# A change to a kernel

A Trainium2 kernel in Tile. Each change is traced through the code before it is run; then its result is given, and at the end why.

## The inputs

From the reference program:

~~~python
D_MODEL = 1024
BATCH = 1
SEQ = 1024
DEPTH = 1
DEC_BATCH = 1
DEC_SEQ = 1024
PAST_LEN = 128
ATT_HEADS = 8
HEAD_DIM = 64
ATT_WIDTH = ATT_HEADS * HEAD_DIM
SSM_WIDTH = D_MODEL - ATT_WIDTH
SSM_GROUP_CH = 16
SSM_GROUPS = SSM_WIDTH // SSM_GROUP_CH
SSM_STATE = 64
MIX_WIDTH = ATT_WIDTH + SSM_WIDTH
IN_COLS = 3 * ATT_WIDTH + SSM_WIDTH
D_FF = 4 * D_MODEL
PLE_DIM = 256
NUM_BUCKETS = 32
REL_MAX_DISTANCE = 1024
DIL_WINDOWS = (128, 512, 2048)
DIL_RATES = (1, 4, 16)
DT_MIN = 0.001
DT_MAX = 0.1
RMS_EPS = 1e-6
NEG_INF = -1e30
kernel_name = 'hybrid_s5_dilated_attention_encoder'
_first_inputs = setup_inputs
_narrow_inputs = setup_inputs
~~~

The reference program's inputs, by name, type and shape:

~~~text
x_prompt: float32 [1, 1024, 1024]
x_sample: float32 [1, 1024, 1024]
p_prompt: float32 [1, 1, 1024, 256]
p_sample: float32 [1, 1, 1024, 256]
rel_bias: float32 [32, 8]
g_mix: float32 [1, 1024]
w_in: float32 [1, 1024, 2048]
ssm_a_re: float32 [1, 2, 32, 64]
ssm_a_im: float32 [1, 2, 32, 64]
ssm_log_dt: float32 [1, 2, 32]
ssm_b_re: float32 [1, 2, 32, 64, 16]
ssm_b_im: float32 [1, 2, 32, 64, 16]
ssm_c_re: float32 [1, 2, 32, 16, 64]
ssm_c_im: float32 [1, 2, 32, 16, 64]
ssm_d: float32 [1, 32, 16]
w_glu: float32 [1, 512, 512]
b_glu: float32 [1, 512]
g_att_out: float32 [1, 512]
g_ssm_out: float32 [1, 512]
w_out: float32 [1, 1024, 1024]
g_mlp: float32 [1, 1024]
w_mlp1: float32 [1, 1024, 4096]
w_mlp2: float32 [1, 4096, 1024]
g_ple: float32 [1, 1024]
w_ple_gate: float32 [1, 1024, 1024]
w_ple_proj: float32 [1, 256, 1024]
g_final: float32 [1024]
~~~

## The kernel

This version passes the check below. Parts that the changes do not touch are left out, as marked.

~~~python
import math
from contextlib import ExitStack
import concourse.bass as bass
import concourse.tile as tile
from concourse import mybir
from concourse._compat import with_exitstack
from concourse.masks import make_identity
F32 = mybir.dt.float32
F32R = mybir.dt.float32r
BF16 = mybir.dt.bfloat16
I32 = mybir.dt.int32
AF = mybir.ActivationFunctionType
ALU = mybir.AluOpType
PSUM = bass.MemoryType.PSUM
P = 128
S = 1024
D = 1024
NG = 32
NCK = 128
NEG = -1e30
def exp_accurate(nc, pool, out, z, n):
    MAGIC = 12582912.0
    k = pool.tile([P, n], F32, tag="ex_k", name="ex_k")
    r = pool.tile([P, n], F32, tag="ex_r", name="ex_r")
    q = pool.tile([P, n], F32, tag="ex_q", name="ex_q")
    ki = pool.tile([P, n], I32, tag="ex_i", name="ex_i")
    v = nc.vector
    v.tensor_scalar(r, z, -87.0, 88.0, op0=ALU.max, op1=ALU.min)
    v.tensor_scalar(k, r, 1.4426950408889634, MAGIC, op0=ALU.mult, op1=ALU.add)
    v.tensor_scalar(k, k, MAGIC, None, op0=ALU.subtract)
    v.scalar_tensor_tensor(r, k, -0.693359375, r, op0=ALU.mult, op1=ALU.add)
    v.scalar_tensor_tensor(r, k, 2.12194440054690583e-4, r, op0=ALU.mult, op1=ALU.add)
    v.tensor_scalar(q, r, 1.0 / 5040.0, None, op0=ALU.mult)
    for c in (1.0 / 720.0, 1.0 / 120.0, 1.0 / 24.0, 1.0 / 6.0, 0.5, 1.0):
        v.scalar_tensor_tensor(q, q, c, r, op0=ALU.add, op1=ALU.mult)
    v.tensor_scalar(k, k, 127.0, 8388608.0, op0=ALU.add, op1=ALU.mult)
    v.tensor_copy(ki, k)
    v.scalar_tensor_tensor(out, q, 1.0, ki.bitcast(F32), op0=ALU.add, op1=ALU.mult)
def cmul(eng, o_re, o_im, a_re, a_im, b_re, b_im, t1, t2):
    eng.tensor_tensor(t1, a_re, b_re, op=ALU.mult)
    eng.tensor_tensor(t2, a_im, b_im, op=ALU.mult)
    eng.tensor_tensor(o_re, t1, t2, op=ALU.subtract)
    eng.tensor_tensor(t1, a_re, b_im, op=ALU.mult)
    eng.tensor_tensor(t2, a_im, b_re, op=ALU.mult)
    eng.tensor_tensor(o_im, t1, t2, op=ALU.add)
def ssm_params(nc, c, pool, ps, ident, a_re, a_im, log_dt, b_re, b_im, c_re, c_im, d, mask16):
    v = nc.vector
    W = NG
    def t(name, shape=None):
        return pool.tile([P] + (shape or [W]), F32, tag=name, name=name)
    def keep(name, shape):
        return c.tile([P] + shape, F32, tag=name, name=name)
# ... lines 53 to 56 left out
    pst = ps.tile([P, 4, P], F32, tag="gp", name="p_ps")
# ... lines 58 to 79 left out
    MAGIC = 12582912.0
    C1, C2, C3 = 6.28125, 0.00193500518798828125, 3.0199159819e-07
    v.tensor_scalar(kk, af, 1.0 / (2.0 * math.pi), MAGIC, op0=ALU.mult, op1=ALU.add)
    v.tensor_scalar(kk, kk, MAGIC, None, op0=ALU.subtract)
    for cc in (C1, C2, C3):
        v.scalar_tensor_tensor(af, kk, -cc, af, op0=ALU.mult, op1=ALU.add)
    PI = 3.1415925
    v.tensor_scalar(af, af, -PI, PI, op0=ALU.max, op1=ALU.min)
    v.scalar_tensor_tensor(kk, af, -1.0, af, op0=ALU.mult, op1=ALU.max)
    v.tensor_scalar(kk, kk, -1.0, math.pi / 2, op0=ALU.mult, op1=ALU.add)
# ... lines 90 to 100 left out
        def b(x):
            return x[:, k:k + 1].to_broadcast([P, k, W])
# ... lines 103 to 113 left out
    v.reciprocal(inv, x1)
    v.tensor_scalar(am1, pw_re[:, 1], -1.0, None, op0=ALU.add)
    v.tensor_tensor(x1, am1, are, op=ALU.mult)
    v.tensor_tensor(x2, pw_im[:, 1], aim, op=ALU.mult)
# ... lines 118 to 138 left out
    def b8(x):
        return x.unsqueeze(2).to_broadcast([P, W, 8])
# ... lines 141 to 157 left out
class Ssm:
    def __init__(self, nc, tabs, pool, ps, pk, ident, b_re, b_im, c_re, c_im, d, mask16, u_scr, y_scr):
        self.nc, self.tabs, self.pool, self.ps, self.pk, self.ident = nc, tabs, pool, ps, pk, ident
        self.io = (b_re, b_im, c_re, c_im, d)
        self.mask16, self.u_scr, self.y_scr = mask16, u_scr, y_scr
        self.st = {}
    def t(self, name, shape, tag=None, bufs=1):
        return self.pool.tile([P] + shape, F32, tag=tag or name, name=name, bufs=bufs)
    def tables(self, b):
        t, g0 = self.t, 4 * b
        low, high = (x[:, :, g0:g0 + 4] for x in self.tabs[0:2])
        ec, es = t("s_ec", [4, 8, 16]), t("s_es", [4, 8, 16])
        y = t("s_y1", [2, 4, 8, 16], "s_r0")
        sh = [P, 4, 8, 16]
        h = [high[:, i].unsqueeze(3).to_broadcast(sh) for i in range(2)]
        w = [low[:, i].unsqueeze(2).to_broadcast(sh) for i in range(2)]
        cmul(self.nc.gpsimd, ec, es, h[0], h[1], w[0], w[1], y[:, 0], y[:, 1])
        self.st["e", b] = tuple(x.rearrange("p g h l -> p g (h l)") for x in (ec, es))
# ... lines 176 to 178 left out
        _, _, _, _, pwt_re, pwt_im, _, fre, fim = self.tabs
# ... lines 180 to 199 left out
    def head(self, b):
        nc, t, v, e, g0 = self.nc, self.t, self.nc.vector, self.nc.gpsimd, 4 * b
        rho = self.tabs[6]
        u, _, wt = self.st["in", b]
        ec, es = self.st["e", b]
        w = t("s_w", [2, 4, P])
        for i in range(2):
            pw = self.ps.tile([P, 4, P], F32, tag="gp", name="s_pw")
# ... lines 208 to 217 left out
        for g in range(0, 4, 2):
            for i, dst in enumerate((bre, bim)):
                pb = self.ps.tile([P, 2, 256], F32, tag="gp", name="s_pb")
# ... lines 221 to 223 left out
        C_, S_ = self.tb(ec), self.tb(es)
# ... lines 225 to 231 left out
        def flat(x):
            return x.rearrange("p a b -> p (a b)")
# ... lines 234 to 246 left out
    def q4(x):
        return x.rearrange("p g (q c) -> p g q c", q=2)
    @staticmethod
    def tb(x):
        return x.unsqueeze(2).to_broadcast([P, 4, 2, NCK])
    def outputs(self, b):
        nc, t, v, g0 = self.nc, self.t, self.nc.vector, 4 * b
        ps, ident = self.pk, self.ident
        _, _, c_re, c_im, d = self.io
        _, _, pv_re, pv_im, _, _, _, _, _ = self.tabs
# ... lines 257 to 265 left out
        pc = ps.tile([P, 4, P], F32, tag="gk", name="s_pc")
# ... lines 267 to 285 left out
        for dr in range(2):
            n = slice(64 * dr, 64 * dr + 64)
            pk = ps.tile([P, 4, P], F32, tag="gk", name="s_pk")
            for g in range(4):
                for x, vx in enumerate((vre, vim)):
                    nc.tensor.matmul(pk[0:16, g], bb[n, x, g],
                                     vx[n, g, 2 * dr:2 * dr + 8].rearrange("p s h -> p (s h)"), start=x == 0, stop=x == 1)
            pks.append(pk[0:16])
        kff = kf[0:16].rearrange("p g a b -> p g (a b)")
        nc.scalar.copy(kff[:, :, 0:128], pks[1])
# ... lines 296 to 301 left out
    def shifts(self, b):
        vre, vim, kf = self.st["out", b]
        tt = self.t("s_t", [4, P])
        for s in range(8):
            self.nc.sync.dma_start(out=tt[16 * s:16 * s + 16],
                                   in_=kf[0:16].rearrange("p g a b -> p g (a b)")[:, :, 16 * (7 - s):16 * (7 - s) + 128])
        self.st["out", b] = (vre, vim, tt)
    def back(self, b):
        e, v = self.nc.gpsimd, self.nc.vector
        ec, es = self.st["e", b]
        sre, bim, t1, sim = self.st["h", b]
        C_, S_, q4 = self.tb(ec), self.tb(es), self.q4
        x = self.t("s_x", [4, 256], "s_r0")
        e.tensor_tensor(q4(t1), q4(sre), C_, op=ALU.mult)
        v.tensor_tensor(q4(bim), q4(sim), C_, op=ALU.mult)
        e.tensor_tensor(q4(x), q4(sim), S_, op=ALU.mult)
        v.tensor_tensor(q4(sre), q4(sre), S_, op=ALU.mult)
        e.tensor_tensor(t1, t1, x, op=ALU.add)
        v.tensor_tensor(bim, bim, sre, op=ALU.subtract)
    def tail(self, b):
# ... lines 322 to 324 left out
        _, bim, t1, _ = self.st["h", b]
        y = t("s_y", [4, 256], "s_t2")
        for g in range(0, 4, 2):
            py = self.ps.tile([P, 2, 256], F32, tag="gp", name="s_py")
# ... lines 329 to 352 left out
def rstd_newton(nc, ss, n_feat, shape, tags, names):
    v = nc.vector
    a, r, q = (pl.tile([P] + shape, F32, tag=tag, name=names + x) for (pl, tag), x in zip(tags, "arq"))
    v.tensor_scalar(a, ss, 1.0 / n_feat, 1e-6, op0=ALU.mult, op1=ALU.add)
    v.tensor_scalar(r.bitcast(I32), a.bitcast(I32), -0.5, 1597463007.0, op0=ALU.mult, op1=ALU.add)
    for _ in range(3):
        if shape == [1]:
            v.scalar_tensor_tensor(q, r, a, r, op0=ALU.mult, op1=ALU.mult)
        else:
            v.tensor_tensor(q, r, r, op=ALU.mult)
            v.tensor_tensor(q, q, a, op=ALU.mult)
# ... lines 364 to 366 left out
class Act:
    def __init__(self, pool, halves=(0, 1)):
        self.pool = pool
        self.hi, self.lo = {}, {}
        for th in halves:
            self.half(th)
    def half(self, th):
        for kq in range(2):
            for d, n in ((self.hi, "h"), (self.lo, "l")):
                d[kq, th] = self.pool.tile([P, 4, 512], F32R, tag="act", name=f"act{n}{kq}{th}")
    def rhs(self, k, th):
        return self.hi[k // 4, th][:, k % 4], self.lo[k // 4, th][:, k % 4]
    def lhs(self, k, T):
        c = slice(P * (T % 4), P * (T % 4) + P)
        return self.hi[k // 4, T // 4][:, k % 4, c], self.lo[k // 4, T // 4][:, k % 4, c]
    def put(self, nc, kq, T, ps):
        c = slice(P * (T % 4), P * (T % 4) + P)
        hi, lo = self.hi[kq, T // 4][:, :, c], self.lo[kq, T // 4][:, :, c]
        nc.scalar.copy(hi, ps)
        return nc.vector.tensor_tensor(lo, ps, hi.bitcast(F32), op=ALU.subtract)
def mm3(nc, out, l, r, first, last):
    nc.tensor.matmul(out, l[0], r[0], start=first, stop=False)
    nc.tensor.matmul(out, l[1], r[0], start=False, stop=False)
    nc.tensor.matmul(out, l[0], r[1], start=False, stop=last)
class Weights:
    def __init__(self, nc, raw, pool, lo_eng):
        self.nc, self.raw, self.pool, self.lo_eng = nc, raw, pool, lo_eng
    def load(self, src, shape, eng=None):
        nc = self.nc
        eng = eng or self.lo_eng
        w = self.raw.tile([P] + shape, F32, tag="raw", name="wraw")
        hi = self.pool.tile([P] + shape, F32R, tag="wh", name="whi")
        lo = self.pool.tile([P] + shape, F32R, tag="wl", name="wlo")
        nc.sync.dma_start(out=w, in_=src)
        nc.scalar.copy(hi, w)
        eng.tensor_tensor(lo, w, hi.bitcast(F32), op=ALU.subtract)
        return hi, lo
    def cols(self, w, c0, nk=8, eng=None):
        return self.load(w[:, c0:c0 + P].rearrange("(k p) c -> p k c", p=P), [nk, P], eng)
    def rows(self, w, k0, c0, width=512):
        return self.load(w[P * k0:P * k0 + 2 * P, c0:c0 + width].rearrange("(k p) c -> p k c", p=P), [2, width])
def tok_rows(ap, T):
    return ap[P * T:P * T + P]
NL = 896
LOAD_AHEAD = 300
FIRST_AHEAD = 2500
FIRST_AT = 7
FINAL_AFTER = 0
U_DVE = (1, 3)
U_AT = {5: [(0, 1)], 3: [(4, 1)], 7: [(4, 0)]}
GLU_END = 4
ATT_AT = 5
GLU_AT = (1,3)
def bias_lines(nc, pool, ps, rel_bias, onehot, maskadd, lines):
    oh = pool.tile([P, NL], F32, name="oh")
    rb = pool.tile([P, P], F32, name="rb")
    ma = pool.tile([8, NL], F32, name="ma")
    ln = pool.tile([8, NL], F32, name="ln")
    nc.sync.dma_start(out=oh, in_=onehot)
    nc.sync.dma_start(out=ma, in_=maskadd)
    nc.vector.memset(rb, 0.0)
    nc.sync.dma_start(out=rb[0:32, 0:8], in_=rel_bias)
    for i in range(2):
        c = slice(448 * i, 448 * i + 448)
        pl = ps.tile([P, 448], F32, tag="gp", name="b_ps")
        nc.tensor.matmul(pl, rb, oh[:, c], start=True, stop=True)
        nc.vector.tensor_tensor(ln[:, c], pl[0:8], ma[:, c], op=ALU.add)
    nc.sync.dma_start(out=lines, in_=ln.unsqueeze(1).to_broadcast([8, P, NL]))
def rstd_rows(nc, small, srcs, n, junks):
    m = len(srcs)
    ss = small.tile([P, m], F32, tag="ss", name="ss")
    for i, src in enumerate(srcs):
        nc.scalar.activation(junks[i], src, AF.Square, accum_out=ss[:, i:i + 1])
    return rstd_newton(nc, ss, n, [m], [(small, "na"), (small, "nr"), (small, "nq")], "n")
def norm_to_act(nc, small, ps, tag, ident, act, T0, srcs, dsts, gbc, nk=8, junks=None):
    r = rstd_rows(nc, small, srcs, nk * P, junks or dsts)
    last = None
    for t, (src, dst) in enumerate(zip(srcs, dsts)):
        nc.vector.scalar_tensor_tensor(dst, src, r[:, t:t + 1], gbc, op0=ALU.mult, op1=ALU.mult)
        for kq in range(nk // 4):
            pt = ps.tile([P, 4, P], F32, tag=tag, name="n_ps")
            for i in range(4):
                k = 4 * kq + i
                nc.tensor.transpose(pt[:, i], dst[:, P * k:P * k + P], ident)
            last = act.put(nc, kq, T0 + t, pt)
    return last
class PhaseA:
    def __init__(self, nc, tc, ctx, early, g_mix, w_in, ident, scr):
        self.nc, self.w_in, self.ident, self.scr = nc, w_in, ident, scr
        self.wraw = early
        def pool(name, bufs, **k):
            return ctx.enter_context(tc.tile_pool(name=name, bufs=bufs, reuse_waits="tile", **k))
        self.actp = pool("Aa", 8)
        self.wp = pool("Aw", 5)
        self.zp = pool("Az", 3)
        self.sm = pool("As", 4)
        self.pg = pool("Ag", 3, space=PSUM)
        self.pp = pool("Agp", 2, space=PSUM)
        self.gbc = early.tile([P, 2, 640], F32, tag="bt", name="gmix", bufs=1).rearrange("p a b -> p (a b)")[:, 0:D]
        self.g_mix = g_mix
        self.last = None
        self.W = Weights(nc, self.wraw, self.wp, nc.vector)
    def norm(self, x, xp, groups=(4, 4), loads=()):
        nc = self.nc
        act = Act(self.actp)
        T = 0
        for gi, n in enumerate(groups):
            xts = []
            for t in range(n):
                xt = xp.tile([P, D], F32, tag="xt", name="xt")
                nc.sync.dma_start(out=xt, in_=tok_rows(x, T + t))
                xts.append(xt)
            if loads:
                loads[gi]()
            junks = [xp.tile([P, D], BF16, tag="junk", name="junk", bufs=1) for _ in range(n)]
            self.last = norm_to_act(nc, self.sm, self.pt, "tp", self.ident, act, T, xts, xts, self.gbc, 8, junks)
            T += n
        return act
    def moved(self, act, store):
        dr = self.scr["act"]
        tiles = [d[kq, th] for th in range(2) for d in (act.hi, act.lo) for kq in range(2)]
        for i, t in enumerate(tiles):
            t = t.bitcast(F32).rearrange("p k c -> p (k c)")
            if store:
                self.nc.sync.dma_start(out=dr[i], in_=t)
            else:
                self.nc.sync.dma_start(out=t, in_=dr[i])
        return act
    def wu(self, f, eng=None):
        return self.W.cols(self.w_in, 1536 + P * f, eng=eng)
    def fm(self, act, th, wb):
        o = self.pg.tile([P, 512], F32, tag="g", name="ag")
        for k in range(8):
            mm3(self.nc, o, (wb[0][:, k], wb[1][:, k]), act.rhs(k, th), k == 0, k == 7)
        return o
    def u(self, s, act, wbs):
        nc, scr = self.nc, self.scr
        for th in range(2):
            for f in range(4):
                o = self.fm(act, th, wbs[f])
                us = self.zp.tile([P, 8, 64], F32, tag="z", name="us")
                nc.scalar.copy(us, o.rearrange("p (c s) -> p s c", s=8))
                for g in range(8):
                    nc.sync.dma_start(out=scr["u"][8 * f + g, :, :, s, 64 * th:64 * th + 64].rearrange("s h c -> h s c"),
                                      in_=us[16 * g:16 * g + 16])
    def wqk(self, pp):
        return [(nm, i, 2 * pp + k, self.W.cols(self.w_in, 512 * i + P * (2 * pp + k)))
                for k in range(2) for i, nm in enumerate(("zq", "zk"))]
    def qk(self, s, act, between):
        nc, scr = self.nc, self.scr
        for pp in range(2):
            ws = self.wqk(pp)
            for th in range(2):
                between(2 * pp + th)
                c = slice(512 * th, 512 * th + 512)
                for nm, i, p, wb in ws:
                    o = self.fm(act, th, wb)
                    z = self.zp.tile([P, 2, 512], F32R, tag="z", name="z")
                    sc = 0.125 if i == 0 else 1.0
                    nc.scalar.activation(z[:, 0], o, AF.Copy, scale=sc)
                    nc.vector.scalar_tensor_tensor(z[:, 1], o, sc, z[:, 0].bitcast(F32), op0=ALU.mult, op1=ALU.subtract)
                    nc.sync.dma_start(out=scr[nm, s, p][:, :, c].rearrange("x p c -> p x c"), in_=z.bitcast(F32))
    def v(self, s, act, between=None):
        nc, scr = self.nc, self.scr
        wbs = [self.W.rows(self.w_in, 2 * i, 1024) for i in range(4)]
        for T in range(8):
            if between and T == 4:
                between()
            o = self.pg.tile([P, 512], F32, tag="g", name="ag")
            for k in range(8):
                wb = wbs[k // 2]
                mm3(nc, o, act.lhs(k, T), (wb[0][:, k % 2], wb[1][:, k % 2]), k == 0, k == 7)
            z = self.zp.tile([P, 2, 512], F32R, tag="z", name="zv")
# ... lines 540 to 548 left out
class PhaseB:
    def __init__(self, nc, tc, ctx, early, ident, scr):
        self.nc, self.tc, self.ident, self.scr = nc, tc, ident, scr
        self.early = early
        def pool(name, bufs, **k):
            return ctx.enter_context(tc.tile_pool(name=name, bufs=bufs, reuse_waits="tile", **k))
# ... lines 555 to 558 left out
        self.ap = pool("Ba", 1)
        self.sm = pool("Bsm", 2)
        self.np = pool("Bn", 5)
        self.ld.append(pool("Bl1", 1))
        self.ps_s = pool("Bps", 2, space=PSUM)
        self.ps_o = pool("Bpo", 1, space=PSUM)
# ... lines 565 to 567 left out
    def pair(self, s, p, n):
        nc, scr, ident = self.nc, self.scr, self.ident
# ... lines 570 to 572 left out
        def first(shape, dt, tag, name):
            if n % 2:
                return ld.tile(shape, dt, tag=name, name=name)
            return self.early.tile(shape, dt, tag=tag, name=name, bufs=3 if tag == "raw" else 1)
        with self.tc.high_priority(offset=FIRST_AHEAD if n == 0 else LOAD_AHEAD):
            for h in range(2):
                t = first([P, S], F32R, "raw", f"q{h}") if h == 0 else ld.tile([P, S], F32R, tag=f"q{h}", name=f"q{h}")
                r = slice(64 * h, 64 * h + 64)
                nc.sync.dma_start(out=t.bitcast(F32), in_=scr["zq", s, p][:, r])
                q.append(t)
                ks = []
                for hl in range(2):
                    t = first([P, S], F32R, "raw", f"k{h}{hl}") if h == 0 else ld.tile([P, S], F32R, tag=f"k{h}{hl}", name=f"k{h}{hl}")
                    nc.sync.dma_start(out=t.bitcast(F32), in_=scr["zk", s, p][hl, r].unsqueeze(0).to_broadcast([2, 64, S]))
                    ks.append(t)
                k.append(ks)
            for hl in range(2):
                zv = scr["zv", s][hl][:, P * p:P * p + P]
                a = ld.tile([P, 4, 2, P], F32R, tag=f"vc{hl}", name=f"vc{hl}")
                for r in range(4):
                    nc.sync.dma_start(out=a[:, r].bitcast(F32),
                                      in_=zv[64:1088].rearrange("(f m r) e -> r m f e", m=P, r=4)[r])
                vc.append(a)
                b = ld.tile([P, 9, P], F32R, tag=f"v64{hl}", name=f"v64{hl}")
                nc.sync.dma_start(out=b.bitcast(F32), in_=zv.rearrange("(j m) e -> m j e", m=P))
                v64.append(b)
            bt = first([P, 2, 640], F32, "bt", "bt")
            lines = scr["lines"]
            for h in range(2):
# ... lines 602 to 604 left out
        sta = self.sm.tile([P, 2, 2, 8], F32, tag="sta", name="sta")
        stb = self.sm.tile([P, 4, 2, 2, 2], F32, tag="stb", name="stb")
        ota = self.op.tile([P, S], F32, tag="ota", name="ota")
        otb = self.op.tile([P, S], F32, tag="otb", name="otb")
        for blk in range(8):
            isA, b = blk < 4, blk % 4
            po = self.ps_o.tile([P, 2, 256], F32, tag="po", name="po")
            for h in range(2):
                pss = self.ps_s.tile([P, 2, 256], F32, tag="ps", name="pss")
                sb = self.sp.tile([P, 2, 256], F32, tag="sb", name="sb")
                for u in range(2):
                    w = slice(0, 256)
                    if isA:
                        i = 2 * b + u
                        w = slice(64 if i == 0 else 0, 192 if i == 7 else 256)
                        ql = q[h][:, P * i:P * i + P]
                        kr = [k[h][hl][:, P * i - 64 + w.start:P * i - 64 + w.stop] for hl in range(2)]
                        bias = bt[:, h, w]
                        nm, dn = sta[:, 0, h, i:i + 1], sta[:, 1, h, i:i + 1]
                    else:
                        ql = q[h][:, 512 * u + b:512 * u + b + 509:4]
                        kr = [k[h][hl][:, b:S:4] for hl in range(2)]
# ... lines 627 to 632 left out
                    if w.stop < 256:
                        v.memset(sb[:, u, w.stop:256], 0.0)
                    v.tensor_tensor_reduce(out=sb[:, u, w], in0=pss[:, u, w], in1=bias, op0=ALU.add, op1=ALU.min,
                                           scale=-1.0, scalar=1e30, accum_out=nm)
                    nc.scalar.activation(sb[:, u, w], sb[:, u, w], AF.Exp, bias=nm, scale=-1.0, accum_out=dn)
                pt = self.ps_t.tile([P, 4, P], F32, tag="pt", name="pt")
                for u in range(2):
                    for kt in range(2):
                        slot = 2 * u + kt if isA else 2 * kt + u
                        nc.tensor.transpose(pt[:, slot], sb[:, u, P * kt:P * kt + P], ident)
                hi = self.ptp.tile([P, 4, P], F32R, tag="pth", name="pth")
                lo = self.ptp.tile([P, 4, P], F32R, tag="ptl", name="ptl")
                nc.scalar.copy(hi, pt)
                v.tensor_tensor(lo, pt, hi.bitcast(F32), op=ALU.subtract)
                out = po[:, h]
                if isA:
                    seq = [([x[:, 2 * b + 1] for x in v64], slice(1, 3), slice(0, 256)),
                           ([x[:, 2 * b] for x in v64], slice(0, 1), slice(0, 128)),
                           ([x[:, 2 * b + 2] for x in v64], slice(3, 4), slice(128, 256))]
                else:
                    seq = [([x[:, b, kt] for x in vc], slice(2 * kt, 2 * kt + 2), slice(0, 256)) for kt in range(2)]
                for n_, (hl, part) in enumerate(((0, hi), (1, hi), (0, lo))):
                    for m_, (vv, sl, oc) in enumerate(seq):
                        nc.tensor.matmul(out[:, oc], vv[hl], part[:, sl].rearrange("p a c -> p (a c)"),
                                         start=n_ + m_ == 0, stop=n_ == 2 and m_ == len(seq) - 1)
            for h in range(2):
                rows = slice(64 * h, 64 * h + 64)
                if isA:
                    nc.scalar.copy(ota[rows, 256 * b:256 * b + 256], po[rows, h])
                else:
                    nc.scalar.copy(otb[rows, b:S:4], po[rows, h])
        sd = scr["st", s, p]
        nc.sync.dma_start(out=sd, in_=stb.rearrange("p r k h f -> p (r k h f)"))
        sx = self.sm.tile([P, 4, 2, 2, 2], F32, tag="sx", name="sx")
        nc.sync.dma_start(out=sx.rearrange("p j k h f -> p j (k h f)"),
                          in_=bass.AP(sd.tensor, sd.offset, [[8, P], [1024, 4], [1, 8]]))
        def tk(x):
            return x.rearrange("p h (f j) -> p j h f", j=4)
        m = self.sm.tile([P, 2, 8], F32, tag="m", name="m")
        ea = self.sm.tile([P, 2, 8], F32, tag="ea", name="ea")
        eb = self.sm.tile([P, 2, 8], F32, tag="eb", name="eb")
        dn = self.sm.tile([P, 2, 8], F32, tag="dn", name="dn")
        v.tensor_tensor(tk(m), tk(sta[:, 0]), sx[:, :, 0], op=ALU.min)
        v.tensor_tensor(ea, m, sta[:, 0], op=ALU.subtract)
        v.tensor_tensor(tk(eb), tk(m), sx[:, :, 0], op=ALU.subtract)
# ... lines 678 to 685 left out
        at = self.ap.tile([P, 8, 2, 64], F32, tag="at", name="at")
        tb = self.ap.tile([P, 4, 2, 64], F32, tag="tb", name="tb")
        for tq in range(2):
            for src, w, dst in ((ota, ea, at[:, 4 * tq:4 * tq + 4]), (otb, eb, tb)):
                if n == 7 and src is otb:
                    px = self.ps_s.tile([P, 4, P], F32, tag="ps", name="px")
                elif n == 7 and tq == 1:
                    px = self.ps_o.tile([P, 4, P], F32, tag="po", name="px")
                else:
                    px = self.ps_x.tile([P, 4, P], F32, tag="px", name="px")
                for i in range(4):
                    T = 4 * tq + i
                    nc.tensor.transpose(px[:, i], src[:, P * T:P * T + P], ident)
                ww = w[:, :, 4 * tq:4 * tq + 4].rearrange("p h t -> p t h").unsqueeze(3).to_broadcast([P, 4, 2, 64])
                v.tensor_tensor(dst, px.rearrange("p t (h e) -> p t h e", h=2), ww, op=ALU.mult)
            (v if n == 7 else nc.gpsimd).tensor_tensor(at[:, 4 * tq:4 * tq + 4], at[:, 4 * tq:4 * tq + 4], tb, op=ALU.add)
        nc.sync.dma_start(out=scr["att", s][:, :, P * p:P * p + P].rearrange("t p e -> p t e"),
                          in_=at.rearrange("p t h e -> p t (h e)"))
class Glu:
    def __init__(self, nc, tc, ctx, io, ident, ones, scr, ps):
        self.nc, self.io, self.ident, self.ones, self.scr, self.ps = nc, io, ident, ones, scr, ps
        def pool(name, bufs, **k):
            return ctx.enter_context(tc.tile_pool(name=name, bufs=bufs, reuse_waits="tile", side="right", **k))
        self.one = pool("G1", 1)
        self.two = pool("G2", 2)
        self.W = Weights(nc, self.two, self.two, nc.gpsimd)
        self.cols = self.one.tile([P, 8], F32, name="cols")
        nc.sync.dma_start(out=self.cols[:, 0:4], in_=io["b_glu"].rearrange("(f p) -> p f", p=P))
        nc.sync.dma_start(out=self.cols[:, 4:8], in_=io["g_ssm_out"].rearrange("(f p) -> p f", p=P))
        nc.vector.tensor_scalar(self.cols, self.cols, 0.5, None, op0=ALU.mult)
    def run(self, s):
        nc, io, scr, cols = self.nc, self.io, self.scr, self.cols
# ... lines 718 to 720 left out
        for f in range(4):
            yt = self.two.tile([P, 8, NCK], F32, tag="yt", name="yt")
            nc.sync.dma_start(out=yt, in_=scr["y"][8 * f:8 * f + 8, :, :, s].rearrange("g h t c -> (g h) t c"))
            g_ = self.one.tile([P, S], F32, tag=f"g{f}", name=f"g{f}")
            z = yt.rearrange("p s c -> p (s c)")
            e = self.one.tile([P, S], F32, tag="ge", name="ge")
# ... lines 727 to 730 left out
            v.scalar_tensor_tensor(g_.rearrange("p (c s) -> p s c", s=8), e.rearrange("p (s c) -> p s c", s=8), 1.0, yt,
                                   op0=ALU.add, op1=ALU.mult)
            gt.append(g_)
        for th in range(2):
            c = slice(512 * th, 512 * th + 512)
            hi = self.one.tile([P, 4, 512], F32R, tag="ghi", name="ghi")
            lo = self.one.tile([P, 4, 512], F32R, tag="glo", name="glo")
# ... lines 738 to 740 left out
            for f in range(4):
                wb = self.W.cols(io["w_glu"], P * f, 4)
                o = self.ps.tile([P, 512], F32, tag="gp", name="glu")
                for k in range(4):
                    mm3(nc, o, (wb[0][:, k], wb[1][:, k]), (hi[:, k], lo[:, k]), k == 0, k == 3)
                sg = self.two.tile([P, 512], F32, tag="sg", name="sg")
                nc.scalar.activation(sg, o, AF.Tanh, bias=cols[:, f:f + 1], scale=0.5)
                v.scalar_tensor_tensor(gt[f][:, c], sg, 1.0, gt[f][:, c], op0=ALU.add, op1=ALU.mult)
            sq = self.one.tile([P, 4, 512], F32, tag="ghi", name="sq")
# ... lines 750 to 752 left out
            o = self.ps.tile([P, 512], F32, tag="gp", name="ssq")
# ... lines 754 to 757 left out
            dg = self.two.tile([P, 4, P], F32, tag="sg", name="dg")
            sh = [P, 4, P]
            v.tensor_tensor(dg, self.ident.unsqueeze(1).to_broadcast(sh), r.unsqueeze(2).to_broadcast(sh), op=ALU.mult)
            r = self.ps.tile([P, 512], F32, tag="gp", name="rows")
# ... lines 762 to 765 left out
class AttNorm:
    def __init__(self, nc, pool, tag, small, ps, ptag, ident, g, io, scr, load=False):
        self.nc, self.pool, self.tag, self.small, self.ps, self.ptag = nc, pool, tag, small, ps, ptag
        self.ident, self.scr, self.g = ident, scr, g
        if load:
            nc.sync.dma_start(out=g, in_=io["g_att_out"].partition_broadcast(P))
    def put(self, nc, kq, T, ps):
        o = self.pool.tile([P, 4, P], F32, tag=self.tag, name="ato")
        nc.scalar.copy(o, ps)
        nc.sync.dma_start(out=self.scr["mixa", self.s][:, :, P * T:P * T + P].rearrange("f p c -> p f c"), in_=o)
    def run(self, s, T0, n):
        nc = self.nc
        self.s = s
        ats = []
        for t in range(n):
            at = self.pool.tile([P, 512], F32, tag=self.tag, name="att")
            nc.sync.dma_start(out=at, in_=self.scr["att", s][T0 + t])
            ats.append(at)
        junk = self.pool.tile([P, 512], F32, tag=self.tag, name="junk")
        norm_to_act(nc, self.small, self.ps, self.ptag, self.ident, self, T0, ats, ats, self.g, 4, [junk] * n)
class Blocks:
    def __init__(self, pool):
        self.pool = pool
        self.b = {}
    def half(self, i):
        for j in range(2):
            self.b[i, j] = self.pool.tile([P, 4, 512], F32, tag="act", name=f"blk{i}{j}")
    def put(self, nc, kq, T, ps):
        return nc.scalar.copy(self.b[T // 4, kq][:, :, P * (T % 4):P * (T % 4) + P], ps)
class PhaseC:
    def __init__(self, nc, tc, ctx, bp, io, ident, scr):
        self.nc, self.tc, self.io, self.ident, self.scr = nc, tc, io, ident, scr
        self.bp = bp
        def pool(name, bufs, **k):
            return ctx.enter_context(tc.tile_pool(name="C" + name, bufs=bufs, reuse_waits="tile", **k))
# ... lines 801 to 806 left out
        self.gp = pool("g", 1)
        self.sm = pool("n", 4)
        self.pm1 = pool("p1", 3, space=PSUM)
        self.pm2 = pool("p2", 5, space=PSUM)
    def gvec(self, src, n):
        g = self.gp.tile([P, D], F32, tag="gbc", name="gbc")
        self.nc.sync.dma_start(out=g[:, 0:n], in_=src.partition_broadcast(P))
        return g[:, 0:n]
    def norm(self, h, gb, a, i):
        a.half(i)
        fts = [self.sp.tile([P, D], F32, tag="s", name="ft") for _ in range(4)]
        junks = [self.gp.tile([P, D], BF16, tag="junk", name="junk") for _ in range(4)]
        norm_to_act(self.nc, self.sm, self.pm1, "m1", self.ident, a, 4 * i, h[4 * i:4 * i + 4], fts, gb, 8, junks)
    def split(self, pool, tag, src, shape, lo_eng):
        hi = pool.tile([P] + shape, F32R, tag=tag[0], name="hi")
        lo = pool.tile([P] + shape, F32R, tag=tag[1], name="lo")
        self.nc.scalar.copy(hi, src)
        lo_eng.tensor_tensor(lo, src, hi.bitcast(F32), op=ALU.subtract)
        return hi, lo
    def product(self, a, b, ts=range(4)):
        nc = self.nc
        banks = {t: self.pm2.tile([P, 512], F32, tag="m2", name="m2") for t in ts}
        a, b = ([x[:, k] for x in y for k in range(x.shape[1])] for y in (a, b))
        nk = len(a)
        for k in range(nk):
            ah, al = self.split(self.ops, ("ah", "al"), a[k], [512], nc.vector)
            bh, bl = self.split(self.ops, ("bh", "bl"), b[k], [512], nc.gpsimd)
            for t in ts:
                c = slice(P * t, P * t + P)
                mm3(nc, banks[t], (ah[:, c], al[:, c]), (bh, bl), k == 0, k == nk - 1)
        return banks
    def strassen(self, A, s1, B, t2, read, end=(range(4),)):
        nc = self.nc
        v, g = nc.vector, nc.gpsimd
        def each(out, x, y):
            for i, (o, p, q) in enumerate(zip(out, x, y)):
                (v if i else g).tensor_tensor(o, p, q, op=ALU.subtract)
        read(1, self.product([A[0, 0]], B[0, 0]))
        each(B[0, 0], B[0, 1], B[0, 0])
        each(t2, B[1, 1], B[0, 0])
        read(2, self.product([A[0, 1]], B[1, 0]))
        v.tensor_tensor(s1, A[1, 0], A[1, 1], op=ALU.add)
        v.tensor_tensor(A[1, 0], A[0, 0], A[1, 0], op=ALU.subtract)
        v.tensor_tensor(A[0, 0], s1, A[0, 0], op=ALU.subtract)
# ... lines 851 to 853 left out
        v.tensor_tensor(A[0, 1], A[0, 1], A[0, 0], op=ALU.subtract)
# ... lines 855 to 860 left out
    def rows(nc, w, r0, pool, tag):
        t = pool.tile([P, 2, D], F32, tag=tag, name="wr_" + tag)
        nc.sync.dma_start(out=t, in_=w[r0:r0 + 2 * P].rearrange("(k p) c -> p k c", p=P))
        return [t[:, :, 512 * l:512 * l + 512] for l in range(2)]
    @classmethod
    def first(cls, nc, bp, io, scr, s):
        A = {}
        for j, nm in enumerate(("mixa", "ssm")):
            A[0, j] = cls.mixed(nc, bp, ("a0", "b0")[j], scr, s, 0, nm)
            u = [cls.rows(nc, io["w_out"], 256 * m, bp, "ba"[m] + "1") for m in range(2)] if j == 0 else u
        return A, {(0, l): [x[l] for x in u] for l in range(2)}
    @staticmethod
    def mixed(nc, pool, tag, scr, s, i, nm):
        t = pool.tile([P, 4, 512], F32, tag=tag, name=f"mix{i}{nm}")
        nc.sync.dma_start(out=t, in_=scr[nm, s][:, :, 512 * i:512 * i + 512].rearrange("f p c -> p f c"))
        return t
    def diff(self):
        return [self.bp.tile([P, 2, 512], F32, tag="t2", name="t2", bufs=2) for _ in range(2)]
    def square_weights(self, w):
        u = {(j, m): self.rows(self.nc, w, 512 * j + 256 * m, *((self.actp, "act") if j == 0 else (self.bp, "ba"[m] + "1")))
             for j in range(2) for m in range(2)}
        return {(j, l): [u[j, m][l] for m in range(2)] for j in range(2) for l in range(2)}, self.diff()
    def extra(self, tag):
        return self.bp.tile([P, 4, 512], F32, tag=tag, name="x_" + tag)
    def into_h(self, h, u2, new, last, half=None):
        nc = self.nc
        v = nc.vector
        def add(T, l, x, eng):
            o = h[T][:, 512 * l:512 * l + 512]
            eng.tensor_tensor(o, o, x, op=ALU.add)
        dst = {1: [(0, 0)], 2: [(0, 0)], 6: [], 5: [(0, 1), (4, 1)], 3: [(0, 1)], 7: [(4, 1), (4, 0)], 4: [(4, 0)]}
        def read(i, banks):
            for t in range(4):
                if i == 1 and new:
                    nc.scalar.copy(u2[:, t], banks[t])
                elif i in (1, 6):
                    v.tensor_tensor(u2[:, t], u2[:, t], banks[t], op=ALU.add)
                for T0, l in dst[i]:
                    add(T0 + t, l, banks[t], v)
            if i in U_AT and last:
                for T0, l in U_AT[i]:
                    for t in range(4):
                        add(T0 + t, l, u2[:, t], v if t in U_DVE else nc.gpsimd)
            if i == 3 and half:
                half()
        return read
    def run(self, s, x, p, y, first=None):
        nc, io, scr, ident = self.nc, self.io, self.scr, self.ident
        v = nc.vector
        pm1 = self.pm1
        A, B = first or self.first(nc, self.bp, io, scr, s)
# ... lines 912 to 917 left out
        for T in range(8):
            ht = self.hp.tile([P, D], F32, tag=f"h{T}", name=f"h{T}")
            nc.sync.dma_start(out=ht, in_=tok_rows(x, T))
            h.append(ht)
        u2 = self.hp.tile([P, 4, 512], F32, tag="u2", name="u2")
        s1 = self.actp.tile([P, 4, 512], F32, tag="act", name="s1")
        gb = self.gvec(io["g_mlp"], D)
        fa = Act(self.actp, ())
        self.strassen(A, s1, B, t2, self.into_h(h, u2, True, True, lambda: self.norm(h, gb, fa, 0)))
        u2 = self.hp.tile([P, 4, 512], F32, tag="u2", name="u2")
        for ch in range(8):
            hid = [self.bp.tile([P, 2, 2, 512], F32, tag=f"a{i}", name=f"hid{i}") for i in range(2)]
            def weights(blk):
                ws = []
                for kq in range(2):
                    w = self.raw.tile([P, 4, P], F32, tag="raw", name="w1")
                    nc.sync.dma_start(out=w, in_=io["w_mlp1"][512 * kq:512 * kq + 512, 512 * ch + P * blk:512 * ch + P * blk + P]
                                      .rearrange("(k p) c -> p k c", p=P))
                    ws.append(self.split(self.wp, ("w", "w"), w, [4, P], nc.gpsimd))
                return ws
            def hidden(blk, th, ws):
                o = pm1.tile([P, 512], F32, tag="m1", name="m1")
                for k in range(8):
                    hi, lo = ws[k // 4]
                    mm3(nc, o, (hi[:, k % 4], lo[:, k % 4]), fa.rhs(k, th), k == 0, k == 7)
                z = hid[th][:, blk // 2, blk % 2]
                nc.scalar.activation(z, o, AF.Relu)
                nc.scalar.activation(z, z, AF.Square)
            for g in range(2):
                if ch == 0 and g == 0:
                    ws = [weights(blk) for blk in range(2)]
                    for th in range(2):
                        if th == 1:
                            self.norm(h, gb, fa, 1)
                        for blk in range(2):
                            hidden(blk, th, ws[blk])
                else:
                    for blk in (2 * g, 2 * g + 1):
                        ws = weights(blk)
# ... lines 957 to 962 left out
            if ch < 7:
                t2 = [self.bp.tile([P, 2, 512], F32, tag="t2", name="t2", bufs=2)]
                s1 = self.sp.tile([P, 2, 512], F32, tag="s", name="s1")
                self.strassen({(i, j): hid[i][:, j] for i in range(2) for j in range(2)}, s1, b, t2,
                              self.into_h(h, u2, ch == 0, ch == 6))
            else:
                pa = {}
                for th in range(2):
                    for k in range(2):
                        pa[th, k] = [self.wp.tile([P, 512], F32R, tag="w", name="pa") for _ in range(2)]
                    for tp in range(2):
                        pp = pm1.tile([P, 2, 2, P], F32, tag="m1", name="pp")
                        for t in range(2):
                            pr = self.raw.tile([P, 256], F32, tag="raw", name="pr")
                            nc.sync.dma_start(out=pr, in_=tok_rows(p, 4 * th + 2 * tp + t))
                            for k in range(2):
                                nc.tensor.transpose(pp[:, k, t], pr[:, P * k:P * k + P], ident)
                        for k in range(2):
                            hi, lo = (x[:, 256 * tp:256 * tp + 256] for x in pa[th, k])
                            src = pp[:, k].rearrange("p t c -> p (t c)")
                            nc.scalar.copy(hi, src)
                            v.tensor_tensor(lo, src, hi.bitcast(F32), op=ALU.subtract)
                wph = self.actp.tile([P, 2, D], F32R, tag="act", name="wph")
                wpl = self.actp.tile([P, 2, D], F32R, tag="act", name="wpl")
                for k in range(2):
                    for l in range(2):
                        c = slice(512 * l, 512 * l + 512)
                        wr = self.raw.tile([P, 512], F32, tag="raw", name="wr")
                        nc.sync.dma_start(out=wr, in_=tok_rows(io["w_ple_proj"], k)[:, c])
                        nc.scalar.copy(wph[:, k, c], wr)
                        nc.gpsimd.tensor_tensor(wpl[:, k, c], wr, wph[:, k, c].bitcast(F32), op=ALU.subtract)
                gb = self.gvec(io["g_ple"], D)
                e = Blocks(self.actp)
                for i in range(2):
                    for l in range(2):
                        banks = self.product([hid[i][:, j] for j in range(2)], b[0, l] + b[1, l])
                        for t in range(4):
                            o = h[4 * i + t][:, 512 * l:512 * l + 512]
                            v.tensor_tensor(o, o, banks[t], op=ALU.add)
                    self.norm(h, gb, e, i)
                    if i == 0:
                        gB, gt2 = self.square_weights(io["w_ple_gate"])
            if s == 0 and ch < 7:
                if ch == 0:
                    N = AttNorm(nc, self.raw, "raw", self.sm, pm1, "m1", ident, self.gvec(io["g_att_out"], 512), io, scr)
# ... lines 1008 to 1011 left out
        g22 = self.actp.tile([P, 4, 512], F32, tag="act", name="g22")
        def final(Ts):
            junks = [self.gp.tile([P, D], BF16, tag="junk", name="junk") for _ in Ts]
            r = rstd_rows(nc, self.sm, [h[T] for T in Ts], D, junks)
            for j, T in enumerate(Ts):
                v.scalar_tensor_tensor(h[T], h[T], r[:, j:j + 1], gf, op0=ALU.mult, op1=ALU.mult)
                nc.sync.dma_start(out=tok_rows(y, T), in_=h[T])
        def gated(i, T, l, pre):
            o2 = pm1.tile([P, 512], F32, tag="m1", name="pj")
            tc_ = slice(P * (T % 4), P * (T % 4) + P)
            c = slice(512 * l, 512 * l + 512)
            for k in range(2):
                hi, lo = pa[T // 4, k]
                mm3(nc, o2, (hi[:, tc_], lo[:, tc_]), (wph[:, k, c], wpl[:, k, c]), k == 0, k == 1)
            sg = self.raw.tile([P, 512], F32, tag="raw", name="sg")
            nc.scalar.activation(sg, pre, AF.Sigmoid)
            v.tensor_tensor(sg, sg, o2, op=ALU.mult)
            (v if i == 4 else nc.gpsimd).tensor_tensor(h[T][:, c], h[T][:, c], sg, op=ALU.add)
        def read(i, banks):
            for t in banks:
# ... lines 1032 to 1039 left out
                if i in (2, 3, 7, 4):
                    pre = self.raw.tile([P, 512], F32, tag="raw", name="pre")
                    v.tensor_tensor(pre, (g2 if i in (2, 4) else g22)[:, t], banks[t], op=ALU.add)
                    gated(i, t if i in (2, 3) else 4 + t, 0 if i in (2, 4) else 1, pre)
            if i == 7:
                with self.tc.high_priority(offset=-FINAL_AFTER):
# ... lines 1046 to 1050 left out
def encoder_kernel(ctx, tc, io, y_prompt, y_sample):
    nc = tc.nc
    c = ctx.enter_context(tc.tile_pool(name="const", bufs=1))
    ident = c.tile([P, P], F32, name="ident")
    make_identity(nc, ident)
    ones = c.tile([P, P], F32, name="ones")
    nc.gpsimd.memset(ones, 1.0)
    m16 = c.tile([16, 16], F32, name="m16")
    scr = {"u": tc.dram_tile([NG, 8, 16, 2, NCK], F32, name="u_scr"),
           "y": tc.dram_tile([NG, 16, 8, 2, NCK], F32, name="y_scr"),
           "act": tc.dram_tile([8, P, 2048], F32, name="act_scr"),
           "lines": tc.dram_tile([8, P, NL], F32, name="lines")}
    for s in range(2):
        scr["zv", s] = tc.dram_tile([2, 1152, 512], F32, name=f"zv{s}")
        scr["att", s] = tc.dram_tile([8, P, 512], F32, name=f"att{s}")
        scr["mixa", s] = tc.dram_tile([4, P, S], F32, name=f"mixa{s}")
        scr["ssm", s] = tc.dram_tile([4, P, S], F32, name=f"ssm{s}")
        for p in range(4):
            scr["st", s, p] = tc.dram_tile([P, 32], F32, name=f"st{s}{p}")
            for nm in ("zq", "zk"):
                scr[nm, s, p] = tc.dram_tile([2, P, S], F32, name=f"{nm}{s}{p}")
    xs, ps_, ys = (io["x_prompt"], io["x_sample"]), (io["p_prompt"], io["p_sample"]), (y_prompt, y_sample)
    ssm_in = [io[n] for n in ("ssm_b_re", "ssm_b_im", "ssm_c_re", "ssm_c_im", "ssm_d")]
    with ExitStack() as ab:
        right = ExitStack()
        keep = right.enter_context(tc.tile_pool(name="keep", bufs=1, side="right"))
        early = ab.enter_context(tc.tile_pool(name="early", bufs=3, reuse_waits="tile"))
        with ExitStack() as as_:
            A = PhaseA(nc, tc, as_, early, io["g_mix"], io["w_in"], ident, scr)
            ps_gp = A.pp
            with tc.tile_pool(name="prep", bufs=1, side="right", reuse_waits="tile") as prep:
                with (tc.tile_pool(name="x", bufs=8, side="right", reuse_waits="tile") as xp,
                      tc.tile_pool(name="Ap", bufs=3, space=PSUM, reuse_waits="tile") as A.pt):
                    wbs = []
                    eng = nc.gpsimd
                    def first():
                        nc.sync.dma_start(out=A.gbc, in_=io["g_mix"].partition_broadcast(P))
                        wbs.append(A.wu(0, eng))
                    act = A.norm(xs[1], xp, (2, 2, 4), (first, lambda: wbs.append(A.wu(1, eng)),
                                                        lambda: wbs.extend((A.wu(2, eng), A.wu(3, eng)))))
                    after = A.last
                    A.moved(act, True)
                    A.u(1, act, wbs)
                    act = A.norm(xs[0], xp)
                    A.u(0, act, [A.wu(f, eng) for f in range(4)])
                nc.sync.dma_start(out=m16, in_=io["m16"])
                hold = ab.enter_context(ExitStack())
                hold.enter_context(tc.issue_after(after.ins if hasattr(after, "ins") else after))
                tabs = ssm_params(nc, keep, prep, ps_gp, ident, io["ssm_a_re"], io["ssm_a_im"], io["ssm_log_dt"],
                                  *ssm_in, m16)
                bias_lines(nc, prep, ps_gp, io["rel_bias"], io["onehot"], io["maskadd"], scr["lines"])
                hold.close()
            ssmp = right.enter_context(tc.tile_pool(name="ssm", bufs=1, side="right", reuse_waits="tile"))
            pk = as_.enter_context(tc.tile_pool(name="Ak", bufs=3, space=PSUM, reuse_waits="tile"))
            M = Ssm(nc, tabs, ssmp, ps_gp, pk, ident, *ssm_in, m16, scr["u"], scr["y"])
            M.step(0)
            A.v(0, act, lambda: M.step(1))
            A.qk(0, act, lambda p: M.step(2 + p) if p < 3 else None)
            act = A.moved(Act(A.actp), False)
            A.qk(1, act, lambda p: M.step(5 + p) if p < 3 else None)
            A.v(1, act)
        right.close()
        with ExitStack() as bs:
            B = PhaseB(nc, tc, bs, early, ident, scr)
            with ExitStack() as gs:
                G = Glu(nc, tc, gs, io, ident, ones, scr, B.ps_g)
                for n in range(GLU_END):
                    B.pair(n // 4, n % 4, n)
                    if n in GLU_AT:
                        G.run(GLU_AT.index(n))
            bp = ctx.enter_context(tc.tile_pool(name="Cb", bufs=1, reuse_waits="tile", side="right"))
            for n in range(GLU_END, 8):
                if n == FIRST_AT:
                    first = PhaseC.first(nc, bp, io, scr, 0)
                if n == ATT_AT:
                    np_ = B.np
                    gatt = np_.tile([P, 512], F32, tag="gatt", name="gatt", bufs=1)
                    N = AttNorm(nc, np_, "an", B.sm, B.ps_x, "px", ident, gatt, io, scr, True)
# ... lines 1129 to 1131 left out
    with ExitStack() as cs:
        C = PhaseC(nc, tc, cs, bp, io, ident, scr)
        for s in range(2):
            C.run(s, xs[s], ps_[s], ys[s], first if s == 0 else None)
_INS = ["x_prompt", "x_sample", "p_prompt", "p_sample", "rel_bias", "g_mix", "w_in", "ssm_a_re", "ssm_a_im",
        "ssm_log_dt", "ssm_b_re", "ssm_b_im", "ssm_c_re", "ssm_c_im", "ssm_d", "w_glu", "b_glu", "g_att_out",
        "g_ssm_out", "w_out", "g_mlp", "w_mlp1", "w_mlp2", "g_ple", "w_ple_gate", "w_ple_proj", "g_final"]
_STEPS = (1, 2, 3, 4, 5, 6, 7, 8, 15, 27, 50, 91, 166, 305, 559)
def _constants():
    import numpy as np
    def bucket(rel):
        return sum(abs(rel) >= t for t in _STEPS) + (16 if rel > 0 else 0)
    onehot = np.zeros((P, NL), np.float32)
    mask = np.full((NL,), NEG, np.float32)
# ... lines 1146 to 1157 left out
def kernel(**inputs):
# ... lines 1159 to 1166 left out
    for name, a in given.items():
        arrays[f"in_{name}_dram"] = a
        ap = nc.dram_tensor(f"in_{name}_dram", a.shape, mybir.dt.from_np(a.dtype), kind="ExternalInput").ap()
        if name.startswith(("x_", "p_")):
            ap = ap[0, 0] if a.ndim == 4 else ap[0]
        elif name not in ("rel_bias", "g_final", "onehot", "maskadd", "m16"):
            ap = ap[0]
        io[name] = ap
    outs = [nc.dram_tensor(f"out_{i}_dram", (1, S, D), F32, kind="ExternalOutput").ap() for i in range(2)]
# ... lines 1176 to 1180 left out
~~~

## The check

Each version is built for the chip and then run in the instruction-level simulator with its race detector on. The run must end, and the outputs must be finite and agree with the reference within bounds. A version can fail by a data race, a semaphore race, a deadlock, NaN or inf, wrong values, a read of memory that it has not written, or a refusal by the build. The simulator fills memory that was never written with NaN and refuses most reads of bytes that still belong to an earlier tile. Tile gives a tile its slot at its first write; tiles of one tag take their slots in the order in which the code first writes them, while other ready work may be reordered; a deadlock over slots is found when the kernel is built.

## Change 1, to the kernel above

~~~diff
--- before.py
+++ after.py
@@ -411,6 +411,7 @@
 LOAD_AHEAD = 300
 FIRST_AHEAD = 2500
 FIRST_AT = 7
+STARTS = (2, 2, 4)
 FINAL_AFTER = 0
 U_DVE = (1, 3)
 U_AT = {5: [(0, 1)], 3: [(4, 1)], 7: [(4, 0)]}
@@ -476,7 +477,7 @@
                 xt = xp.tile([P, D], F32, tag="xt", name="xt")
                 nc.sync.dma_start(out=xt, in_=tok_rows(x, T + t))
                 xts.append(xt)
-            if loads:
+            if loads and loads[gi]:
                 loads[gi]()
             junks = [xp.tile([P, D], BF16, tag="junk", name="junk", bufs=1) for _ in range(n)]
             self.last = norm_to_act(nc, self.sm, self.pt, "tp", self.ident, act, T, xts, xts, self.gbc, 8, junks)
@@ -1085,9 +1086,8 @@
                     eng = nc.gpsimd
                     def first():
                         nc.sync.dma_start(out=A.gbc, in_=io["g_mix"].partition_broadcast(P))
-                        wbs.append(A.wu(0, eng))
-                    act = A.norm(xs[1], xp, (2, 2, 4), (first, lambda: wbs.append(A.wu(1, eng)),
-                                                        lambda: wbs.extend((A.wu(2, eng), A.wu(3, eng)))))
+                        wbs.extend((A.wu(0, eng), A.wu(1, eng)))
+                    act = A.norm(xs[1], xp, STARTS, (None, first, lambda: wbs.extend((A.wu(2, eng), A.wu(3, eng)))))
                     after = A.last
                     A.moved(act, True)
                     A.u(1, act, wbs)
~~~

### Trace

1. The diff, hunk by hunk.
- Hunk 1 adds the constant `STARTS = (2, 2, 4)`, the same tuple the call held before.
- Hunk 2 changes the guard in `PhaseA.norm` to `if loads and loads[gi]:`, so a `None` entry is skipped.
- Hunk 3 moves a second weight load into `first()` (`A.wu(0, eng)`, `A.wu(1, eng)`) and changes `loads` to `(None, first, lambda ...)`. It touches `A.gbc` (pool `early`, tag "bt", bufs=1), tag "raw" (bufs 3), tags "wh" and "wl" (pool "Aw", bufs 5), and the list `wbs`.

2. Groups. `STARTS` gives gi=0: n=2, T=0,1; gi=1: n=2, T=2,3; gi=2: n=4, T=4..7. The total is 8 tiles of 128 rows, which matches S = 1024. No index changes.

3. The guard at the other call. `A.norm(xs[0], xp)` has `loads=()`, which is false, so `loads[gi]` is never evaluated. At the first call `loads` has three entries for three groups, and `loads[0]` is `None` and is skipped without a call.

4. Order of `wbs`. gi=1 extends with wu(0), wu(1); gi=2 extends with wu(2), wu(3). `A.u(1, act, wbs)` reads `wbs[f]` for f = 0..3 after `norm` returns, and finds columns 1536 + 128·f in the right order.

5. Slots of the weight tags. Four hi tiles and four lo tiles live against 5 slots per tag, as many as before. Tag "raw" has 3 slots and four `wraw` tiles; the fourth needs the release of one of the three before it, which follows that tile's `nc.scalar.copy(hi, w)` and the GpSimd `tensor_tensor(lo, w, hi...)`. Those two need only the DMA and free "wh"/"wl" slots, so no cycle forms here.

6. Who writes `A.gbc`, and when? The tile is made in `PhaseA.__init__`: `self.gbc = early.tile([P, 2, 640], F32, tag="bt", name="gmix", bufs=1).rearrange(...)[:, 0:D]`. That line writes nothing. The only printed write is inside `first()`: `nc.sync.dma_start(out=A.gbc, in_=io["g_mix"].partition_broadcast(P))`. `PhaseA.__init__` is printed in full, and it only stores `self.g_mix`. The lines of `encoder_kernel` between the construction of `A` and the `norm` call are printed too and hold no other write.

7. Is the write still traced before the first read? The loop by hand:
- gi=0: two DMAs into `xt`; `loads[0]` is `None`, nothing runs; then `norm_to_act(..., self.gbc, 8, junks)` with T0=0. Inside it, t=0: `nc.vector.scalar_tensor_tensor(dst, src, r[:, t:t + 1], gbc, op0=ALU.mult, op1=ALU.mult)` reads all 128 partitions × 1024 floats of `gbc`. t=1 reads them again.
- gi=1: two DMAs into `xt`; `first()` runs and only now issues the DMA into `A.gbc`; reads for T=2,3 follow the write.
- gi=2: reads for T=4..7 follow the write.
Before the change `first` was `loads[0]` and ran ahead of the gi=0 `norm_to_act`. Now two reads are traced ahead of the only write.

8. Could the scheduler still put the DMA first? Dependencies come from the access history of the tile in trace order. At the gi=0 reads the history holds no writer, so they get no read-after-write wait. The DMA comes later in the trace and is a write after those reads; the tracked edge makes it wait for them. The order is therefore fixed the wrong way round, not left open, and the reads for T=0 and T=1 meet bytes that nothing wrote under the name "gmix".

9. What do those bytes hold? "gmix" is the first tile of tag "bt"; the `bt` tiles of `PhaseB.pair` come much later. Tile gives the slot at the first write, and here a read comes ahead of it. How the builder treats a read of a tile with no write yet is not shown by the printed lines, and the Trainium skill does not say. In the simulator unwritten memory is NaN, so if the read were let through, `dst` for tokens 0..255 of `x_sample` would be NaN, pass through `nc.tensor.transpose` and `act.put`, and spread into `scr["u"]`, `scr["act"]` and the output.

10. Remaining places. `A.last` is still the last `act.put` of gi=2, so `tc.issue_after` gets the same anchor. In the trace the `gbc` DMA stands before the wu(0) load, as it did before the change, and the x loads for T=0,1 that its awaited reads need are traced earlier, so nothing waits in a circle. The PSUM tag "tp" is untouched. `step`, `ssm_params` and `kernel` are partly left out and are traced after this point.

11. Weighing. One fault is certain on every schedule: the Vector instruction for T=0 reads `gbc` before `first()` has written it. NaN downstream is a consequence and comes second; a refusal at build time is possible but rests on builder behaviour that is not printed. No race is expected, since the later write is ordered behind the reads. The forecast is a failure on a read of memory that was never written.

Verdict before the run: it reads memory that it has not written, or goes out of bounds (chance of passing: 2 in 100).

### Result

The version read memory that it had not written, or went out of bounds.

~~~text
RuntimeError: Attempt to read data for sbuf tensor gmix_128 (id: 9) accessed memory that's uninitialized
~~~

## Trying a fix

Steps 6 to 8 found it: `gmix_128` is the tile behind `A.gbc`, made under the name "gmix", and the message refuses its read as uninitialized. The repair must trace its DMA before group 0's `norm_to_act`; slot 0 of `loads` does so and leaves the weights in group 1.

~~~diff
--- before.py
+++ after.py
@@ -1087,6 +1087,6 @@
                     def first():
                         nc.sync.dma_start(out=A.gbc, in_=io["g_mix"].partition_broadcast(P))
-                        wbs.extend((A.wu(0, eng), A.wu(1, eng)))
-                    act = A.norm(xs[1], xp, STARTS, (None, first, lambda: wbs.extend((A.wu(2, eng), A.wu(3, eng)))))
+                    act = A.norm(xs[1], xp, STARTS, (first, lambda: wbs.extend((A.wu(0, eng), A.wu(1, eng))),
+                                                     lambda: wbs.extend((A.wu(2, eng), A.wu(3, eng)))))
                     after = A.last
                     A.moved(act, True)
~~~

`first()` again writes all 1024 columns of `A.gbc` after the first two x loads and ahead of the first read, so that read waits for the DMA. Weight order stays 0, 1, 2, 3. Against the original kernel only wu(0) moves, to group 1; tag "raw" still has four tiles over three slots, and the fourth waits for copies already traced. The eight `xt` tiles fit eight slots. A hidden second fault is unlikely. Chance of passing: 95 in 100.

The patched version passed the check.

The pass confirms that tracing `first()` in group 0 is enough, and it showed no second fault; the patched version was not run on a chip. The patch cures the fault, since the first read now has a writer to wait for. It gives up the late `g_mix` load, while wu(0) stays in group 1. The guard `if loads and loads[gi]:` remains but no longer meets a `None`. A DMA placed directly before the `A.norm` call would also serve.

## Why change 1 failed

The rule comes from the message: SBUF bytes that a Vector instruction reads, as here, must be written before they are read. The order that breaks it comes from the code. The same reads stand in the original kernel, protected there by `first` being `loads[0]`.

A chip would be harmed too (not run): the code multiplies tokens 0..255 of `x_sample` (2 tiles of 128) by whatever SBUF held instead of `g_mix`.

The trace in hindsight. Step 7 decided it, together with step 6.

Step 10 is false in one clause: "`kernel` ... traced after this point". `kernel` declares the DRAM tensors in `io` that `encoder_kernel` takes, so those lines come earlier; this does not touch the fault.

Step 9's doubt is settled: the build let the read through and the simulator refused it, before any NaN was reported. Step 8's claim that the DMA waits behind the two reads follows from Tile's tracking of write-after-read dependencies in trace order; the message does not show that edge itself.

To carry over. When load callbacks are shifted between the groups of a loop, list every tile that each callback writes, and check that the write is still traced before the first read of that tile; it may stand in the same group as that read, as it does in the patch.
